# A change to a kernel

A Trainium2 kernel in raw Bass. Each change is traced through the code before it is run; then its result is given, and at the end why.

## The inputs

From the reference program:

~~~python
D_MODEL = 1024
BATCH = 1
SEQ = 256
DEPTH = 2
CTX_LEN = 256
GRID_W = 64
N_MIXERS = 2
N_LAYERS_A = (DEPTH + 1) // 2
N_LAYERS_B = DEPTH // 2
BRANCH_WIDTH = D_MODEL
DA_HEAD_DIM = 64
DA_HEADS = BRANCH_WIDTH // (2 * DA_HEAD_DIM)
DA_QK_WIDTH = DA_HEADS * 2 * DA_HEAD_DIM
DA_IN_WIDTH = 2 * DA_QK_WIDTH + 2 * BRANCH_WIDTH
GQ_HEAD_DIM = 128
GQ_HEADS = BRANCH_WIDTH // GQ_HEAD_DIM
GQ_KV_HEADS = 2
GQ_Q_WIDTH = GQ_HEADS * GQ_HEAD_DIM
GQ_KV_WIDTH = GQ_KV_HEADS * GQ_HEAD_DIM
GQ_IN_WIDTH = GQ_Q_WIDTH + 2 * GQ_KV_WIDTH + BRANCH_WIDTH
ROPE_THETA = 10000.0
Q_BLOCK = 128
NORM_EPS = 1e-6
DEPTH_2 = 1
CHUNK = 64
HEAD_DIM = 64
MIX_WIDTH = D_MODEL
A_WIDTH = MIX_WIDTH // 2
B_WIDTH = MIX_WIDTH - A_WIDTH
A_HEADS = A_WIDTH // HEAD_DIM
B_HEADS = B_WIDTH // HEAD_DIM
KV_LATENT = 128
IDX_HEADS = 4
IDX_DIM = 32
TOPK_MAX = 256
NUM_BUCKETS = 32
MAX_DISTANCE = 128
ROPE_BASE = 10000.0
RMS_EPS = 1e-6
GN_EPS = 1e-5
IN_WIDTH = sum(IN_SIZES)
_drawn_inputs = setup_inputs
def setup_inputs(seed=0):
    out = dict(first_inputs(seed))
    for name, value in second_inputs(seed + 1).items():
        if name != "x":
            out[name + "_2"] = value
    return out
def setup_inputs(seed=0):
    import zlib
    import numpy as np
    out = dict(_drawn_inputs(seed))
    spreads = {}
    factors = {'b_qk_g': 3.729,
     'q_norm_w_2': 8.0,
     'k_norm_w_2': 8.0,
     'kv_norm_w_2': 8.0,
     'rel_bias_2': 14.674,
     'ret_gn_w_2': 103.063,
     'ret_gn_b_2': 93.225,
     'norm2_w_2': 13.773}
    for name, (base, spread) in spreads.items():
        noise = np.random.default_rng([zlib.crc32(name.encode()), seed]).standard_normal(out[name].shape)
        drawn = base * np.exp(spread * noise) if base else spread * noise
        out[name] = __import__('jax').numpy.asarray(drawn.astype(out[name].dtype))
    for name, factor in factors.items():
        out[name] = (out[name] * factor).astype(out[name].dtype)
    return out
~~~

## The kernel

This version passes the check below. Parts that the changes do not touch are left out, as marked.

~~~python
import math
from contextlib import ExitStack
import concourse.bass as bass
from concourse import mybir
F32 = mybir.dt.float32
F32R = mybir.dt.float32r
ALU = mybir.AluOpType
ACTF = mybir.ActivationFunctionType
AX_X = mybir.AxisListType.X
P = 128
D = 1024
KT = D // P
XT = 2
NT = 4
COLS = 512
HALF_KT = 4
RING = 3
RAW = 6
HEADS = 8
# ... lines 20 to 30 left out
FIRST, SECOND = range(HALF_KT), range(HALF_KT, KT)
class Sequence:
    def __init__(self, moved):
        self.moved, self.count, self.last = moved, {}, None
    def note(self, ins, sem):
        self.count[sem.name] = self.count.get(sem.name, 0) + 1
        self.last = (sem, self.count[sem.name])
    def freed(self, ins, name):
        self.last = self.moved(name)
# ... lines 40 to 44 left out
GATE_IN1 = {(1, 0): 0, (2, 1): 1}
# ... lines 46 to 54 left out
    for stage, chunks in (("out0", 2), ("in1", 5), ("out1", 2), ("in2", 6), ("out2", 2)):
# ... lines 56 to 64 left out
    return plan
GEMM_CHUNKS = {"ada0": 4, "in0": 8, "ada0g": 2, "ada1": 6, "out0": 2, "in1": 5, "out1": 2, "in2": 6, "out2": 2}
def gemm_tiles(stage, chunk):
# ... lines 68 to 74 stand in the diff
STEPS0 = [(n // HEADS + XT * light, n % HEADS) for n in range(XT * HEADS) for light in range(2)]
TILES0 = [0, 2, 1, 3]
FEATURE_TILES = {"turn_o0": TILES0, "turn_o1": [0, 1], "turn_o2": [0, 1]}
# ... lines 78 to 80 left out
def banks_plan():
    order = {b: [] for b in range(8)}
    place = {}
    def put(name, bank):
        place[name] = (bank, len(order[bank]))
        order[bank].append(name)
    turn = [0]
    def gemm_unit(stage, c, t):
        put((stage, c, t), turn[0] % 2)
        turn[0] += 1
    def units(stage, chunks):
# ... lines 92 to 94 left out
    def norm(stage, ks=range(KT)):
        for k in ks:
            put((stage, k), 2 + k % 4)
# ... lines 98 to 135 left out
        for s in range(2):
            put(("gate0", s, c), 6 + s)
    to_feature("turn_o0", TILES0[1:])
# ... lines 139 to 144 stand in the diff
    for c in range(2):
        put(("ada1", 4 + c, 0), 6 + c)
        put(("gate1", 0, c), 6 + c)
# ... lines 148 to 197 left out
def block_kernel(nc, a, out):
# ... lines 199 to 202 left out
    place = banks_plan()
    ctx = ExitStack()
    with ctx:
        def sb(name, shape, dt=F32):
            return ctx.enter_context(nc.sbuf_tensor(name, shape, dt))
        def sem(name):
            return ctx.enter_context(nc.semaphore(name))
        xs = sb("xs", [P, NT, D])
        with ExitStack() as parts:
            act_hi = parts.enter_context(nc.sbuf_tensor("act_hi", [P, KT, NT * P], F32R))
            act_lo = parts.enter_context(nc.sbuf_tensor("act_lo", [P, KT, NT * P], F32R))
# ... lines 214 to 221 left out
        zbuf = sb("zbuf", [P, NT, D])
        gate0 = sb("gate0", [P, 2, D])
        sc = sb("sc", [P, 8, COLS])
        ident = sb("ident", [P, P])
# ... lines 226 to 232 left out
        mod = sb("mod", [P, 2, 2, KT, 2])
        zero = sb("zero", [P, 1])
        rope_a = sb("rope_a", [P, 2, XT, 32])
        rope_b = sb("rope_b", [P, 2, XT, 64])
# ... lines 237 to 239 left out
        qk_g = sb("qk_g", [P, 2, P])
# ... lines 241 to 243 left out
        ss = sb("ss", [P, 256])
        ms = sb("ms", [P, 128])
        rstd = sb("rstd", [P, 128])
        half_neg = sb("half_neg", [P, 16])
        nmax = sb("nmax", [P, 2, 2])
# ... lines 249 to 252 left out
        xn = zbuf
# ... lines 254 to 263 left out
        v_flat = vbuf[:].rearrange("p t n -> p (t n)")
# ... lines 265 to 284 left out
        psum = ctx.enter_context(nc.psum_tensor("psum", [P, 8, COLS], F32))
# ... lines 286 to 289 left out
        s_adaused = sem("ada_first_half_used")
        full = [sem(f"bank{b}_full") for b in range(8)]
        free = [sem(f"bank{b}_free") for b in range(8)]
        s_v, s_a, s_g = sem("vector_seq"), sem("scalar_seq"), sem("pool_seq")
        s_cin, s_xin, s_par, s_par1, s_par2 = sem("consts_in"), sem("x_in"), sem("params_in"), sem("ada1_params_in"), sem("block2_in")
        s_cst = sem("cstat_ready")
        s_mod = sem("mod_rows_ready")
        s_silu = sem("silu_exp")
        s_silu_v = sem("silu_cols")
        s_xn, s_h, s_act = sem("xn_ready"), sem("act_hi_ready"), sem("act_ready")
        s_rot, s_attn = sem("rot_ready"), sem("attn_in_ready")
        s_mx, s_ex, s_comb, s_pt = sem("max_ready"), sem("exp_ready"), sem("probs_ready"), sem("probsT_ready")
        s_tanh, s_sq = sem("tanh_ready"), sem("square_sum_ready")
        s_powin, s_powout = sem("mean_ready"), sem("rstd_ready")
        s_tok = sem("gated_ready")
        s_rinv = sem("rinv_ready")
        s_lamin, s_lamout = sem("lambda_sums"), sem("lambda_exps")
        s_toep, s_toepw, s_toepr, s_idx = sem("toep_ready"), sem("toep_written"), sem("toep_read"), sem("idx_relu_ready")
        s_store = sem("stored")
        s_outr = sem("out_ready")
        s_yc = sem("centred")
# ... lines 311 to 316 stand in the diff
        N_CIN = 9
        N_PAR, N_LATE = 3, 9
        mrow0g = gate0[:, 0, :]
        def mod_rows(l, c):
            if l == 0:
                return mrow[:, c * COLS:(c + 1) * COLS]
            return sc[:, 5 + c % 2, :] if c < HALF_KT else mrow0g[:, (c - 4) * COLS:(c - 3) * COLS]
# ... lines 324 to 358 left out
        def w_views(g):
            key = halves[g]
# ... lines 361 to 369 left out
        for g, (stage, c, h) in enumerate(halves):
# ... lines 371 to 376 left out
            else:
                key = (stage, c, 1) if stage == "gu" else (stage, c, gemm_tiles(stage, c)[-1])
# ... lines 379 to 381 left out
        for n, (stage, c, h) in enumerate(loads):
# ... lines 383 to 385 left out
        for n, (stage, c, h) in enumerate(loads):
# ... lines 387 to 389 left out
                firsts += 1
                emptied[n] = (s_adaused, firsts)
            else:
# ... lines 393 to 404 stand in the diff
                if i >= 2:
                    order.append(((f"norm{l + 1}", tiles[i - 2]), 1))
                if i < len(tiles):
                    order.append(((f"post{l}", tiles[i]), 1))
            return order
# ... lines 410 to 416 stand in the diff
                           + [(("ka", t), 1) for t in range(XT)]
                           + [(("gn", t), 8) for t in range(XT)] + [(("norm3", t), 1) for t in range(XT)]):
            pow_at[key] = (len(pows), n, width)
# ... lines 420 to 422 left out
        def bank(name, n=COLS):
# ... lines 424 to 426 left out
        def _(sp):
# ... lines 428 to 484 left out
            for t in range(XT):
                sp.wait_ge(s_outr, 2 * (t + 1))
                sp.dma_start(out[0, t * P:(t + 1) * P, :], xs[:, t, :]).then_inc(s_store, 16)
# ... lines 488 to 490 left out
        def bank_free(name):
            return free[place[name][0]]
        def finished(name):
            b, n = place[name]
            return full[b], n + 1
        def moved(name):
            b, n = place[name]
# ... lines 498 to 503 stand in the diff
            return ("in0", 7, t) if stage == "turn_o0" else ("in2", 5, t) if stage == "turn_o2" else last_unit(before_act[stage])
        def last_unit(stage):
            c = GEMM_CHUNKS[stage] - 1
# ... lines 507 to 517 stand in the diff
        before_act = {"norm0": None, "turn_o0": "in0", "norm1": "out0", "turn_o1": "in1", "norm2": "out1",
                      "turn_o2": "in2", "norm3": "out2"}
        rot_units = ([("turn0", c, t) for c in range(4) for t in range(NT)]
                     + [("turn1", c, t) for c in range(3) for t in gemm_tiles("in1", c)]
                     + [("turn_qb", t) for t in range(XT)]
                     + [("turn_kb", t) for t in range(XT)])
        rot_no = {name: n for n, name in enumerate(rot_units)}
# ... lines 525 to 531 stand in the diff
                    + [("gn", t) for t in range(XT)] + [("norm3", t) for t in range(XT)])
        sq_no = {name: n for n, name in enumerate(sq_order)}
        @block.tensor
        def _(pe):
            def begin(name):
                b, n = place[name]
                if n:
                    pe.wait_ge(free[b], n)
# ... lines 540 to 545 stand in the diff
                    if t == 0:
                        pe.wait_ge(s_act, act_base[src] + k + 1)
                elif src in NORM_COLS:
                    if t == 0:
                        pe.wait_ge(*moved((src, k)))
                elif k % HALF_KT == 0:
                    pe.wait_ge(*moved((src, t, k // HALF_KT)))
            def gemm_unit(stage, c, t, ks=range(KT)):
                name = (stage, c, t)
                o = psum[:, place[name][0], :] if ks[0] else begin(name)
                g0 = half_no[(stage, c, 0)]
                n = half_width(halves[g0])
                for k in ks:
                    h, kk = divmod(k, HALF_KT)
                    if kk == 0:
                        pe.wait_ge(s_wlo, g0 + h + 1)
                    hi, lo = w_views(g0 + h)
                    act_ready(stage, c, t, k)
                    x_hi, x_lo = act_hi[:, k, tile_cols(t)], act_lo[:, k, tile_cols(t)]
                    pe.matmul(o[:, 0:n], x_hi, hi[:, kk, :], start=(k == 0), stop=False)
                    pe.matmul(o[:, 0:n], x_hi, lo[:, kk, :], start=False, stop=False)
                    mm = pe.matmul(o[:, 0:n], x_lo, hi[:, kk, :], start=False, stop=(k == KT - 1))
                    if k == HALF_KT - 1 and t == (gemm_tiles(stage, c)[-1] if stage != "gu" else XT - 1):
                        mm.then_inc(s_wused, 1)
                    elif k == KT - 1:
                        mm.then_inc(bank_full(name), 1)
            def ada_half(stage, c, h):
# ... lines 573 to 582 left out
                for kk in range(HALF_KT):
                    mm = pe.matmul(o[32 * kk:32 * kk + 32, :], cstat[:, h * HALF_KT + kk, :], w[:, kk, :],
                                   start=(h == 0), stop=(h == 1))
                if h:
                    mm.then_inc(bank_full(name), 1)
                elif stage != "ada0":
                    mm.then_inc(s_adaused, 1)
            def mod_columns(l, c):
# ... lines 591 to 594 left out
                for blk in range(HALF_KT):
                    mm = pe.matmul(o[:, 2 * blk:2 * blk + 2], rows[:, blk * P:(blk + 1) * P], sel[:, :, 0],
                                   start=True, stop=True)
                mm.then_inc(bank_full(name), 1)
            def gate_row(l, s, c):
                rows = mod_rows(1, 4 + c) if l else mrow0g[:, c * COLS:(c + 1) * COLS]
                pe.wait_ge(*moved(("ada1", 4 + c, 0) if l else ("ada0g", c, 0)))
                name = (f"gate{l}", s, c)
                o = begin(name)
# ... lines 604 to 615 stand in the diff
                    pe.wait_ge(s_tok, tok_base[stage] + feature_no(stage, t) + 1)
                    for h in parts:
                        o = begin((stage, t, h))
                        for i in range(HALF_KT):
                            k = h * HALF_KT + i
                            mm = pe.transpose(o[:, tile_cols(i)], src[:, t, k * P:(k + 1) * P], ident[:])
                        mm.then_inc(bank_full((stage, t, h)), 1)
            def turn(name, blocks=4):
                pe.wait_ge(s_rot, rot_no[name] + 1)
                o = begin(name)
                for i in range(blocks):
                    mm = pe.transpose(o[:, tile_cols(i)], rot_buf(name)[:, tile_cols(i)], ident[:])
                mm.then_inc(bank_full(name), 1)
            def turn_probs(name, src, blocks):
                o = begin(name)
                for i in range(blocks):
                    mm = pe.transpose(o[:, tile_cols(i)], src[:, tile_cols(i)], ident[:])
                mm.then_inc(bank_full(name), 1)
# ... lines 634 to 665 left out
            units = [(c, t) for c in range(6) for t in range(NT)]
# ... lines 667 to 681 left out
            def values0(p):
# ... lines 683 to 687 left out
                for i in range(blocks):
                    mm = pe.matmul(o[:, 0:P], probs[:, tile_cols(i)], vbuf[:, NT - blocks + i, tile_cols(h)],
                                   start=(i == 0), stop=(i == blocks - 1))
                mm.then_inc(bank_full(("pv0", p)), 1)
# ... lines 692 to 704 left out
            to_feature("turn_o0", [2], zbuf)
            gemm_unit("out0", 0, 0)
            gemm_unit("out0", 0, 2)
            to_feature("turn_o0", [1, 3], zbuf)
            gate_row(0, 0, 0)
            gate_row(0, 1, 0)
            gemm_unit("out0", 0, 1)
# ... lines 712 to 720 stand in the diff
                    gemm_unit("in1", *units[n])
                if n >= 2:
                    turn(("turn1", *units[n - 2]), 4 if units[n - 2][0] < 2 else 2)
# ... lines 724 to 729 stand in the diff
                pe.wait_ge(*moved(("turn1", c, t)))
            def scores1(p):
                t, h = divmod(p, HEADS)
                o = begin(("s1", p))
                pe.matmul(o, qT[:, h, tile_cols(t)], kT[:, h // 4, :], start=True, stop=True).then_inc(bank_full(("s1", p)), 1)
            def values1(p):
                t, h = divmod(p, HEADS)
# ... lines 737 to 739 left out
                for i in range(NT):
                    mm = pe.matmul(o[:, 0:P], probs[:, tile_cols(i)], vbuf[:, i, tile_cols(h // 4)],
                                   start=(i == 0), stop=(i == NT - 1))
                mm.then_inc(bank_full(("pv1", p)), 1)
# ... lines 744 to 767 left out
            for t in range(XT):
                pe.wait_ge(*moved(("in2", 0, t)))
                o = begin(("turn_c", t))
                for i, src in enumerate((lat, iq, ik4)):
                    mm = pe.transpose(o[:, tile_cols(i)], src[:, t, :], ident[:])
# ... lines 773 to 935 left out
        def _(act):
# ... lines 937 to 948 left out
            def run_chunk(stage, c, unit, before_norm=False, ahead=4):
                g0 = half_no[(stage, c, 0)]
                tiles = gemm_tiles(stage, c)
                for t in tiles:
                    if t == tiles[-1] and not before_norm:
                        split_through(g0 + 3)
                    unit(c, t)
                if not before_norm:
                    split_through(g0 + ahead)
# ... lines 958 to 965 left out
            def norm_modulated(stage, l, k0=0, k1=KT):
                for k in range(k0, k1 + 2):
                    if k in (0, HALF_KT) and k < k1:
                        act.wait_ge(s_mod, 2 * l + 1 + k // HALF_KT)
                    if k < k1:
                        act.wait_ge(*finished((stage, k)))
                        if k >= 4:
                            act.wait_ge(s_act, act_base[stage] + k - 3)
                        r = slice(0, XT * P)
                        seq.note(act.activation(sc[:, 4 + k % 4, r], psum[:, place[(stage, k)][0], r], ACTF.Identity,
                                                scale=mod[:, l, 0, k, 0:1], bias=mod[:, l, 1, k, 0:1]).then_inc(s_modx, 1), s_modx)
                    if k == 2 and before_act[stage]:
                        act.wait_ge(*finished(last_unit(before_act[stage])))
                    if k >= k0 + 2:
                        act.wait_ge(*moved((stage, k - 2)))
                        seq.note(act.activation(act_hi[:, k - 2, :], sc[:, 4 + (k - 2) % 4, :], ACTF.Copy).then_inc(s_h, 1), s_h)
            def norm(stage):
                act.wait_ge(*finished(last_unit(before_act[stage])))
                c0, r = NORM_COLS[stage], slice(0, XT * P)
                for k in range(KT):
                    act.wait_ge(*finished((stage, k)))
                    seq.note(act.activation(act_hi[:, k, r], psum[:, place[(stage, k)][0], r], ACTF.Identity,
                                            scale=cols[:, c0 + k:c0 + k + 1], bias=zero[:]).then_inc(s_h, 1), s_h)
# ... lines 989 to 1048 left out
            def exp0(p):
# ... lines 1050 to 1054 left out
                for s in range(2):
                    b = place[("s0", p, s)][0]
                    seq.freed(act.activation(sc[:, 2 * (p % 2) + s, 0:n], psum[:, b, 0:n], ACTF.Exp,
                                                 bias=nmax[:, p % 2, s:s + 1], accum_out=rsum[:, p % 2, s:s + 1]).then_inc(bank_free(("s0", p, s)), 1), ("s0", p, s))
            def out0(p):
# ... lines 1060 to 1063 left out
                n0 = 32 + 8 * t + h
                seq.note(act.activation(vecs[:], psum[:, place[("pv0", p)][0], 0:P], ACTF.Square, scale=r,
                                        accum_out=ss[:, n0:n0 + 1]).then_inc(s_hsq, 1), s_hsq)
# ... lines 1067 to 1091 left out
            out0(NT * HEADS - 1)
            to_feature("turn_o0", [2])
            def out_unit(stage, c, t):
                name = (stage, c, t)
                act.wait_ge(*finished(name))
                ps = psum[:, place[name][0], :]
                if c == 0:
# ... lines 1099 to 1105 stand in the diff
                    seq.note(ins.then_inc(s_psq, 1), s_psq)
            def unit_out0(c, t):
                out_unit("out0", c, t)
                if (c, t) == (0, 2):
                    to_feature("turn_o0", [1, 3])
            def norm_square(stage, t, at):
                act.wait_ge(s_res, at + 1)
                square_sum((stage, t), xs[:, t, :],
# ... lines 1114 to 1129 stand in the diff
            def move_turned1(name):
                _, c, t = name
                if c < 2:
                    move(qT[:, 4 * c:4 * c + 4, tile_cols(t)], name, scale=float(P) ** -0.5)
                else:
                    move(kT[:, 0:2, tile_cols(t)], name, n=256)
            def unit1(c, t):
# ... lines 1137 to 1141 left out
                ps = psum[:, place[name][0], :]
                if n >= 2:
                    act.wait_ge(s_powin, pow_at[("qk1", *units1[n - 2])][0] + 1)
                if c == 2:
                    seq.note(act.activation(vbuf[:, t, 0:256], ps[:, 256:512], ACTF.Copy).then_inc(s_a, 1), s_a)
                w = 4 if c < 2 else 2
                square_sum(("qk1", c, t), ps[:, 0:w * P], sc[:, 5 + n % 2, 0:w * P])
# ... lines 1149 to 1154 stand in the diff
                move_turned1(("turn1", *u))
            def exp1(p):
                act.wait_ge(s_mx, NT * HEADS + p + 1)
# ... lines 1158 to 1164 stand in the diff
            for p in range(XT * HEADS):
                if p + 1 < XT * HEADS:
                    if p >= 1:
# ... lines 1168 to 1188 left out
            def small_parts(t):
                name = ("in2", 0, t)
                ps = psum[:, place[name][0], :]
# ... lines 1192 to 1202 left out
            def latent_parts(t):
# ... lines 1204 to 1206 left out
                seq.note(act.activation(cT[:, tile_cols(t)], tp[:, 0:P], ACTF.Copy,
                                         scale=cols[:, C_KV:C_KV + 1]).then_inc(s_a, 1), s_a)
                seq.note(act.activation(iqT[:, tile_cols(t)], tp[:, P:2 * P], ACTF.Copy).then_inc(s_a, 1), s_a)
                seq.freed(act.activation(ikT[:, tile_cols(t)], tp[:, 2 * P:3 * P], ACTF.Copy).then_inc(bank_free(nm), 1), nm)
            def index_relus(t):
                for i in range(4):
                    nm = ("idx", t, i)
                    act.wait_ge(*finished(nm))
                    seq.freed(act.activation(relus[:, t, i, :], psum[:, place[nm][0], 0:256], ACTF.Relu,
                                             scale=32.0 ** -0.5).then_inc(bank_free(nm), 1), nm)
# ... lines 1217 to 1343 left out
        def _(dve):
# ... lines 1345 to 1355 left out
            def run_chunk(stage, c, unit, before_norm=False, ahead=4):
                g0 = half_no[(stage, c, 0)]
                tiles = gemm_tiles(stage, c)
                for t in tiles:
                    if t == tiles[-1] and not before_norm:
                        split_through(g0 + 3)
                    unit(c, t)
                if not before_norm:
                    split_through(g0 + ahead)
            def free_bank(name):
                dve.wait_ge(*seq.last)
                seq.freed(dve.tensor_copy(ss[0:1, 255:256], psum[0:1, place[name][0], 0:1]).then_inc(bank_free(name), 1), name)
            def mean_power(key, sums, width, scale, eps=EPS):
                i, n, w = pow_at[key]
                assert i == seq.count.get(s_powin.name, 0) and w == width, key
                seq.note(dve.tensor_scalar(ms[:, n:n + w], sums, scale, eps, ALU.mult, ALU.add).then_inc(s_powin, 1), s_powin)
            def rs(key):
                i, n, w = pow_at[key]
                dve.wait_ge(s_powout, i + 1)
                return rstd[:, n:n + w]
            def squares(name):
# ... lines 1377 to 1387 stand in the diff
                for k in range(k0, k1 + 2):
                    if k < k1:
                        dve.wait_ge(s_modx, act_base[stage] + k + 1)
                        r = slice(XT * P, NT * P)
                        seq.freed(dve.tensor_scalar(sc[:, 4 + k % 4, r], psum[:, place[(stage, k)][0], r], mod[:, l, 0, k, 1:2],
                                                    mod[:, l, 1, k, 1:2], ALU.mult, ALU.add).then_inc(bank_free((stage, k)), 1), (stage, k))
                    if k >= k0 + 2:
                        dve.wait_ge(s_h, h_base[stage] + k - 1)
                        seq.note(dve.tensor_tensor(act_lo[:, k - 2, :], sc[:, 4 + (k - 2) % 4, :], act_hi[:, k - 2, :].bitcast(F32),
                                                    ALU.subtract).then_inc(s_act, 1), s_act)
            def norm_lo(stage):
                c0, r = NORM_COLS[stage], slice(0, XT * P)
                for k in range(KT):
                    dve.wait_ge(s_h, h_base[stage] + k + 1)
                    seq.freed(dve.scalar_tensor_tensor(out=act_lo[:, k, r], in0=psum[:, place[(stage, k)][0], r],
                                                       scalar=cols[:, c0 + k:c0 + k + 1], in1=act_hi[:, k, r].bitcast(F32),
                                                       op0=ALU.mult, op1=ALU.subtract).then_inc(bank_free((stage, k)), 1), (stage, k))
            def to_feature(stage, tiles, parts=(0, 1)):
                for t in tiles:
                    dve.wait_ge(*finished(features_used(stage, t)))
                    for h in parts:
                        name = (stage, t, h)
                        dve.wait_ge(s_h, h_base[stage] + 2 * feature_no(stage, t) + h + 1)
                        ps = psum[:, place[name][0], :].rearrange("p (k n) -> p k n", k=HALF_KT)
                        r = slice(h * HALF_KT, (h + 1) * HALF_KT)
                        lo, hi = act_lo[:, r, tile_cols(t)], act_hi[:, r, tile_cols(t)].bitcast(F32)
                        if stage == "turn_o0":
                            ins = dve.scalar_tensor_tensor(out=lo, in0=ps, scalar=cols[:, C_SUB:C_SUB + 1], in1=hi,
                                                           op0=ALU.mult, op1=ALU.subtract)
                        else:
                            ins = dve.tensor_tensor(lo, ps, hi, ALU.subtract)
                        seq.freed(ins.then_inc(bank_free(name), 1), name)
            def rope(src, table, heads, half, dst, src_name=None, on_done=None):
# ... lines 1421 to 1433 stand in the diff
                    seq.note(ins.then_inc(s_v, 1), s_v)
                dve.wait_ge(*seq.last)
                seq.note(dve.tensor_tensor(o[:, :, 0, :], ta[:, :, 0, :], tb[:, :, 0, :], ALU.subtract).then_inc(s_v, 1), s_v)
                seq.note(dve.tensor_tensor(o[:, :, 1, :], ta[:, :, 1, :], tb[:, :, 1, :], ALU.add).then_inc(s_rot, 1), s_rot)
# ... lines 1438 to 1443 left out
            seq.note(dve.scalar_tensor_tensor(out=silu_t[:, 1, :], in0=silu_t[:, 1, :], scalar=1.0,
                                               in1=silu_t[:, 0, :], op0=ALU.add, op1=ALU.mult).then_inc(s_v, 1), s_v)
            dve.wait_ge(*seq.last)
            seq.note(dve.tensor_scalar(vecs[0:16, :], silu_t[:, 1, :], 0.5, None, ALU.mult).then_inc(s_silu_v, 1), s_silu_v)
            seq.note(dve.tensor_scalar(ident_r[:], ident[:], 1.0, None, ALU.mult).then_inc(s_v, 1), s_v)
            dve.wait_ge(*finished(("cols",)))
            seq.freed(dve.tensor_copy(cols[:, 0:N_COLS], psum[:, place[("cols",)][0], 0:N_COLS]).then_inc(bank_free(("cols",)), 1), ("cols",))
# ... lines 1451 to 1463 left out
            def mod_sums(l, c):
# ... lines 1465 to 1468 left out
                ps = psum[:, place[nm][0], 0:8].rearrange("p (k s) -> p k s", s=2)
# ... lines 1470 to 1579 left out
            def gates1(c):
                nm = ("gate1", 0, c)
                r = slice(c * COLS, (c + 1) * COLS)
                dve.wait_ge(*finished(nm))
                seq.freed(dve.tensor_tensor(gate1[:, r], psum[:, place[nm][0], :], k_flat[:, D + c * COLS:D + (c + 1) * COLS],
                                            ALU.add).then_inc(bank_free(nm), 1), nm)
                dve.wait_ge(*seq.last)
                seq.note(dve.tensor_tensor(gate1[:, r], gate1[:, r], k_flat[:, 2 * D + c * COLS:2 * D + (c + 1) * COLS], ALU.mult)
                         .then_inc(s_v, 1), s_v)
# ... lines 1589 to 1599 left out
            def post_mean(l, t):
                stage = f"out{l}"
                gate = gate1 if l else gate0[:, t // XT, :]
                dve.wait_ge(*moved((stage, 0, t)))
                seq.note(dve.tensor_tensor(y_tok[:, t, 0:COLS], y_tok[:, t, 0:COLS], gate[:, 0:COLS], ALU.mult).then_inc(s_v, 1), s_v)
                name = (stage, 1, t)
                dve.wait_ge(s_psq, l * NT + gemm_tiles(stage, 1).index(t) + 1)
                n0 = ss_post[(stage, t)]
                seq.note(dve.tensor_tensor(ss[:, n0:n0 + 1], ss[:, n0:n0 + 1], ss[:, n0 + 1:n0 + 2], ALU.add).then_inc(s_v, 1), s_v)
                dve.wait_ge(*seq.last)
                mean_power((f"post{l}", t), ss[:, n0:n0 + 1], 1, 1.0 / D)
                seq.freed(dve.tensor_tensor(y_tok[:, t, COLS:D], psum[:, place[name][0], :], gate[:, COLS:D],
                                            ALU.mult).then_inc(bank_free(name), 1), name)
            def residual(l, t):
                dve.wait_ge(*seq.last)
                seq.note(dve.scalar_tensor_tensor(out=xs[:, t, :], in0=y_tok[:, t, :], scalar=rs((f"post{l}", t)),
                                                   in1=xs[:, t, :], op0=ALU.mult, op1=ALU.add).then_inc(s_res, 1), s_res)
            def norm_mean(stage, t):
                squares((stage, t))
                n0 = ss_norm[(stage, t)]
                mean_power((stage, t), ss[:, n0:n0 + 1], 1, 1.0 / D)
            def normed(stage, t):
                seq.note(dve.tensor_scalar(xn[:, t, :], xs[:, t, :], rs((stage, t)), None, ALU.mult).then_inc(s_xn, 1), s_xn)
            def residual_steps(l, tiles, i):
                stage = f"norm{l + 1}"
                if 1 <= i <= len(tiles):
                    residual(l, tiles[i - 1])
                if i >= 2:
                    norm_mean(stage, tiles[i - 2])
                if i < len(tiles):
# ... lines 1630 to 1647 stand in the diff
                n, w = unit_no[(c, t)], 4 if c < 2 else 2
                name = ("in1", c, t)
                key = ("qk1", c, t)
                squares(key)
                n0 = 80 + 4 * n
                dve.wait_ge(*seq.last)
                seq.note(dve.tensor_reduce(ss[:, n0:n0 + w], sc[:, 5 + n % 2, 0:w * P].rearrange("p (h d) -> p h d", d=P),
# ... lines 1655 to 1673 stand in the diff
                    gates1(GATE_IN1[units1[n - 1]])
            for c in range(3):
                run_chunk("in1", c, unit1, ahead=4 if c else 3)
            def max1(p):
                dve.wait_ge(*finished(("s1", p)))
# ... lines 1679 to 1685 stand in the diff
                seq.freed(dve.tensor_scalar(qT[:, h, tile_cols(t)], psum[:, 7, 0:P], rinv[:, p % 2, 0:1], None,
                                                ALU.mult).then_inc(bank_free(("pv1", p)), 1), ("pv1", p))
            z_units1 = [(c, t) for c in (3, 4) for t in range(XT)]
# ... lines 1689 to 1719 left out
            seq.note(dve.tensor_copy(toep, psum[0:HEADS, place[("bias",)][0], :]).then_inc(s_toep, 1), s_toep)
# ... lines 1721 to 1731 left out
            def query_means(t):
                squares(("qa", t))
                n0 = 120 + 8 * t
# ... lines 1735 to 1987 left out
    half = 32
# ... lines 1989 to 2007 left out
def kernel(**inputs):
# ... lines 2009 to 2017 left out
    for key, v in arrays.items():
        args[key[3:]] = nc.dram_tensor(key, v.shape, mybir.dt.from_np(v.dtype), kind="ExternalInput").ap()
# ... lines 2020 to 2023 left out
~~~

## The check

Each version is built for the chip and then run in the instruction-level simulator with its race detector on. The run must end, and the outputs must be finite and agree with the reference within bounds. A version can fail by a data race, a semaphore race, a deadlock, NaN or inf, wrong values, a read of memory that it has not written, or a refusal by the build. The simulator fills memory that was never written with NaN and refuses most reads of bytes that still belong to an earlier tile. The race detector takes semaphore waits and drains, with what follows from them, as order. Queue order serves between TensorE's matmuls and transposes, except in the row-tile case below; on another engine it does not order a compute instruction's write after an earlier compute instruction's read, whatever the distance. It also counts as data races, when nothing orders them, two engines on one PSUM bank and 32-partition quadrant, reads included; two matmuls from different row tiles of one tiling mode into one bank and quadrant; and two Pool instructions in which different Q7 cores both read or both write the same 16 partitions, the cores being counted from each operand's start partition. A wait on an engine's compute instruction covers its earlier compute instructions. Most reads of SBUF or PSUM bytes last written under another tensor's name are refused, padding included.

## Change 1, to the kernel above

~~~diff
--- before.py
+++ after.py
@@ -68,7 +68,7 @@
     if stage.startswith("ada"):
         return [0]
     if stage == "out0":
-        return TILES0
+        return [0, 1, 2, 3] if chunk else TILES0
     if stage == "in0" or (stage, chunk) == ("in1", 2):
         return [0, 1, 2, 3]
     return [0, 1]
@@ -139,6 +139,8 @@
     units("out0", range(2))
     norm("norm1")
     units("in1", range(3))
+    for k in range(KT):
+        put(("norm1c", k), 4 + k % 2)
     for c in range(3):
         for t in gemm_tiles("in1", c):
             put(("turn1", c, t), 2 + t)
@@ -311,6 +313,7 @@
         s_half = sem("minus_half")
         s_modx, s_psq = sem("x_modulated"), sem("product_square_sum_ready")
         s_mark, s_onehot = sem("taken_ready"), sem("onehot_in")
+        s_xn1 = sem("xn1_ready")
         s_late, s_ka = sem("late_params_in"), sem("keys_normed")
         s_hsq = sem("head_square_sum_ready")
         s_res, s_yret = sem("residual_ready"), sem("retention_head_done")
@@ -393,12 +396,12 @@
                 b, at = place[(stage, c, 0)]
                 emptied[n] = (full[b], at + 1)
         act_base, n = {}, 0
-        for stage, count in (("norm0", 8), ("turn_o0", 8), ("norm1", 8), ("turn_o1", 4), ("norm2", 8),
+        for stage, count in (("norm0", 8), ("turn_o0", 8), ("norm1", 8), ("norm1c", 8), ("turn_o1", 4), ("norm2", 8),
                              ("turn_o2", 4), ("norm3", 8), ("hidden", 2 * FFN_STEPS)):
             act_base[stage] = n
             n += count
-        xn_base = {"norm0": 0, "norm1": 4, "norm2": 8, "norm3": 10}
-        norm_tiles = {"norm0": NT, "norm1": NT, "norm2": XT, "norm3": XT}
+        xn_base = {"norm0": 0, "norm2": 4, "norm3": 6}
+        norm_tiles = {"norm0": range(NT), "norm1": range(XT), "norm1c": range(XT, NT), "norm2": range(XT), "norm3": range(XT)}
         def residual_pows(l, tiles):
             order = []
             for i in range(len(tiles) + 2):
@@ -410,7 +413,8 @@
         pows, pow_at, n = [], {}, 0
         for key, width in ([(("norm0", t), 1) for t in range(NT)]
                            + [(("sub", t), 8) for t in TILES0]
-                           + residual_pows(0, TILES0)
+                           + [((name, t), 1) for pair in ((0, 1), (1, 2)) for t in range(2 * pair[0], 2 * pair[1])
+                              for name in ("post0", "norm1")]
                            + [(("qk1", c, t), 4 if c < 2 else 2) for c in range(3) for t in gemm_tiles("in1", c)]
                            + residual_pows(1, range(XT))
                            + [(("lat", t), 1) for t in range(XT)] + [(("qa", t), 8) for t in range(XT)]
@@ -498,6 +502,12 @@
             return free[b], n + 1
         def tile_cols(t, n=1):
             return slice(t * P, (t + n) * P)
+        def features1(stage, k):
+            return sc[:, 4 + k % 4, 0:XT * P] if stage == "norm1" else v_flat[:, 2048 + XT * P * (k % 4):2048 + XT * P * (k % 4 + 1)]
+        def query_rstd(p):
+            t, h = divmod(p, HEADS)
+            n0 = pow_at[("qk1", h // 4, t)][1] + h % 4
+            return rstd[:, n0:n0 + 1]
         def feature_no(stage, t):
             return FEATURE_TILES[stage].index(t)
         def features_used(stage, t):
@@ -507,11 +517,11 @@
             return (stage, c, gemm_tiles(stage, c)[-1])
         NORM_COLS = {"norm2": C_N1, "norm3": C_N2}
         h_base, n = {}, 0
-        for stage, count in (("norm0", 8), ("turn_o0", 8), ("norm1", 8), ("turn_o1", 4), ("norm2", 8),
+        for stage, count in (("norm0", 8), ("turn_o0", 8), ("norm1", 8), ("norm1c", 8), ("turn_o1", 4), ("norm2", 8),
                              ("turn_o2", 4), ("norm3", 8), ("hidden", 2 * FFN_STEPS)):
             h_base[stage] = n
             n += count
-        act_base = {"norm0": 0, "norm1": 8}
+        act_base = {"norm0": 0, "norm1": 8, "norm1c": 16}
         act_of = {"in0": "norm0", "out0": "turn_o0", "in1": "norm1", "out1": "turn_o1", "in2": "norm2",
                   "out2": "turn_o2", "gu": "norm3"}
         tok_base = {"turn_o0": 0, "turn_o1": NT, "turn_o2": NT + XT}
@@ -525,7 +535,7 @@
         def rot_buf(name):
             return sc[:, rot_no[name] % 3, :]
         z_first0, z_first1 = half_no[("in0", 6, 0)], half_no[("in1", 3, 0)]
-        sq_order = ([("norm0", t) for t in range(NT)] + [("norm1", t) for t in TILES0]
+        sq_order = ([("norm0", t) for t in range(NT)] + [("norm1", t) for t in range(NT)]
                     + [("qk1", c, t) for c in range(3) for t in gemm_tiles("in1", c)]
                     + [("norm2", t) for t in range(XT)] + [("lat", t) for t in range(XT)]
                     + [("qa", t) for t in range(XT)] + [("ka", t) for t in range(XT)]
@@ -540,6 +550,8 @@
                 return psum[:, b, :]
             def act_ready(stage, c, t, k):
                 src = act_of[stage]
+                if (stage, c, t, k) == ("in1", 2, XT, 0):
+                    pe.wait_ge(s_act, act_base["norm1c"] + KT)
                 if c:
                     return
                 if src in act_base:
@@ -604,12 +616,15 @@
                 pe.matmul(o, sel[:, s, :], rows,
                           start=True, stop=True).then_inc(bank_full(name), 1)
             def norm(stage, ks=range(KT)):
-                for t in range(norm_tiles[stage]):
-                    pe.wait_ge(s_xn, xn_base[stage] + t + 1)
+                tiles = norm_tiles[stage]
+                if stage in ("norm1", "norm1c"):
+                    pe.wait_ge(s_xn1, tiles[-1] + 1)
+                else:
+                    pe.wait_ge(s_xn, xn_base[stage] + len(tiles))
                 for k in ks:
                     o = begin((stage, k))
-                    for t in range(norm_tiles[stage]):
-                        mm = pe.transpose(o[:, tile_cols(t)], xn[:, t, k * P:(k + 1) * P], ident[:])
+                    for t in tiles:
+                        mm = pe.transpose(o[:, tile_cols(t - tiles[0])], xn[:, t, k * P:(k + 1) * P], ident[:])
                     mm.then_inc(bank_full((stage, k)), 1)
             def to_feature(stage, tiles, src, parts=(0, 1)):
                 for t in tiles:
@@ -712,9 +727,14 @@
             gemm_unit("out0", 0, 3)
             gate_row(0, 0, 1)
             gate_row(0, 1, 1)
-            for t in TILES0:
-                gemm_unit("out0", 1, t)
-            norm("norm1")
+            gemm_unit("out0", 1, 0)
+            gemm_unit("out0", 1, 1)
+            gemm_unit("out0", 1, 2, FIRST)
+            gemm_unit("out0", 1, 3, FIRST)
+            gemm_unit("out0", 1, 2, SECOND)
+            norm("norm1", FIRST)
+            gemm_unit("out0", 1, 3, SECOND)
+            norm("norm1", SECOND)
             units = [(c, t) for c in range(3) for t in gemm_tiles("in1", c)]
             for n in range(len(units) + 2):
                 if n < len(units):
@@ -724,6 +744,8 @@
                 if n < len(units) and units[n] in BESIDE_IN1:
                     for h in range(2):
                         ada_half("ada1", BESIDE_IN1[units[n]], h)
+                if n < len(units) and units[n][0] == 1:
+                    norm("norm1c", (FIRST, SECOND)[units[n][1]])
                 if n < len(units) and units[n] in GATE_IN1:
                     gate_row(1, 0, GATE_IN1[units[n]])
             for c, t in units:
@@ -1099,7 +1121,7 @@
                     seq.note(act.activation(y_tok[:, t, 0:COLS], ps, ACTF.Copy).then_inc(s_a, 1), s_a)
                 act.wait_ge(*seq.last)
                 n0 = ss_post[(stage, t)]
-                ins = act.activation(sc[:, 7, :], ps, ACTF.Square, accum_out=ss[:, n0 + c:n0 + c + 1])
+                ins = act.activation(zbuf[:, NT - 1, 0:COLS], ps, ACTF.Square, accum_out=ss[:, n0 + c:n0 + c + 1])
                 if c == 0:
                     seq.freed(ins.then_inc(bank_free(name), 1), name)
                 else:
@@ -1114,16 +1136,40 @@
                            sc[:, 2 * (t % 2):2 * (t % 2) + 2, :].rearrange("p a n -> p (a n)"),
                            ss[:, ss_norm[(stage, t)]:ss_norm[(stage, t)] + 1])
             run_chunk("out0", 0, unit_out0)
-            def unit_last0(c, t):
-                out_unit("out0", c, t)
-                i = TILES0.index(t)
-                if i >= 2:
-                    norm_square("norm1", TILES0[i - 2], i - 2)
-            run_chunk("out0", 1, unit_last0, before_norm=True)
-            norm_square("norm1", TILES0[NT - 2], NT - 2)
+            def normed1(t):
+                act.wait_ge(s_powout, pow_at[("norm1", t)][0] + 1)
+                n0 = pow_at[("norm1", t)][1]
+                act.activation(xn[:, t, :], xs[:, t, :], ACTF.Copy, scale=rstd[:, n0:n0 + 1]).then_inc(s_xn1, 1)
+            def modulated1(stage, k):
+                s, last = (0, ("out0", 1, 1)) if stage == "norm1" else (1, ("out0", 1, 3))
+                act.wait_ge(s_mod, 3 + k // HALF_KT)
+                act.wait_ge(*finished(last))
+                act.wait_ge(*finished((stage, k)))
+                ps = psum[:, place[(stage, k)][0], 0:XT * P]
+                scale, bias = mod[:, 1, 0, k, s:s + 1], mod[:, 1, 1, k, s:s + 1]
+                seq.note(act.activation(act_hi[:, k, XT * P * s:XT * P * (s + 1)], ps, ACTF.Identity, scale=scale,
+                                        bias=bias).then_inc(s_h, 1), s_h)
+                if k >= 4:
+                    act.wait_ge(s_act, act_base[stage] + k - 3)
+                seq.freed(act.activation(features1(stage, k), ps, ACTF.Identity, scale=scale, bias=bias)
+                          .then_inc(bank_free((stage, k)), 1), (stage, k))
+            out_unit("out0", 1, 0)
+            norm_square("norm1", 0, 0)
+            out_unit("out0", 1, 1)
+            normed1(0)
+            norm_square("norm1", 1, 1)
+            normed1(1)
             split_through(half_no[("in1", 0, 0)] + 1)
-            norm_square("norm1", TILES0[NT - 1], NT - 1)
-            norm_modulated("norm1", 1)
+            out_unit("out0", 1, 2)
+            for k in FIRST:
+                modulated1("norm1", k)
+            out_unit("out0", 1, 3)
+            for k in SECOND:
+                modulated1("norm1", k)
+            norm_square("norm1", 2, 2)
+            norm_square("norm1", 3, 3)
+            normed1(2)
+            normed1(3)
             split_through(half_no[("in1", 0, 0)] + 2)
             units1 = [(c, t) for c in range(3) for t in gemm_tiles("in1", c)]
             unit_no = {u: n for n, u in enumerate(units1)}
@@ -1149,6 +1195,9 @@
                 if n and units1[n - 1] in BESIDE_IN1:
                     part = BESIDE_IN1[units1[n - 1]]
                     move(mod_rows(1, part), ("ada1", part, 0))
+                if c == 1:
+                    for k in (FIRST, SECOND)[t]:
+                        modulated1("norm1c", k)
             for c in range(3):
                 run_chunk("in1", c, unit1, ahead=4 if c else 3)
             for u in units1[-2:]:
@@ -1158,7 +1207,7 @@
                 if p >= 2:
                     act.wait_ge(*finished(("t1", p - 2)))
                 b = place[("s1", p)][0]
-                seq.freed(act.activation(sc[:, p % 2, :], psum[:, b, :], ACTF.Exp, bias=nmax[:, p % 2, 0:1],
+                seq.freed(act.activation(sc[:, p % 2, :], psum[:, b, :], ACTF.Exp, scale=query_rstd(p), bias=nmax[:, p % 2, 0:1],
                                              accum_out=rsum[:, p % 2, 0:1]).then_inc(bank_free(("s1", p)), 1), ("s1", p))
             exp1(0)
             z_units1 = [(c, t) for c in (3, 4) for t in range(XT)]
@@ -1377,11 +1426,11 @@
                 dve.wait_ge(s_sq, sq_no[name] + 1)
             def norm_in(stage):
                 tiles = norm_tiles[stage]
-                for t in range(tiles):
+                for t in tiles:
                     squares((stage, t))
                     n0 = ss_norm[(stage, t)]
                     mean_power((stage, t), ss[:, n0:n0 + 1], 1, 1.0 / D)
-                for t in range(tiles):
+                for t in tiles:
                     assert seq.count.get(s_xn.name, 0) == xn_base[stage] + t
                     seq.note(dve.tensor_scalar(xn[:, t, :], xs[:, t, :], rs((stage, t)), None, ALU.mult).then_inc(s_xn, 1), s_xn)
             def norm_lo_modulated(stage, l, k0=0, k1=KT):
@@ -1421,13 +1470,17 @@
                 def v(ap):
                     return ap[:, 0:heads * 2 * half].rearrange("p (h s d) -> p h s d", h=heads, s=2)
                 cos, sin = table
-                full_cos = cos.unsqueeze(1).unsqueeze(1).broadcast_to((P, heads, 2, half))
-                one_sin = sin.unsqueeze(1).broadcast_to((P, heads, half))
+                if len(cos.shape) == 3:
+                    full_cos = cos.unsqueeze(1).broadcast_to((P, heads, 2, half))
+                    sins = [sin[:, s].unsqueeze(1).broadcast_to((P, heads, half)) for s in range(2)]
+                else:
+                    full_cos = cos.unsqueeze(1).unsqueeze(1).broadcast_to((P, heads, 2, half))
+                    sins = [sin.unsqueeze(1).broadcast_to((P, heads, half))] * 2
                 x, ta, tb, o = v(src), v(sc[:, 3, :]), v(sc[:, 4, :]), v(dst)
                 dve.wait_ge(*seq.last)
                 seq.note(dve.tensor_tensor(ta, x, full_cos, ALU.mult).then_inc(s_v, 1), s_v)
-                seq.note(dve.tensor_tensor(tb[:, :, 0, :], x[:, :, 1, :], one_sin, ALU.mult).then_inc(s_v, 1), s_v)
-                ins = dve.tensor_tensor(tb[:, :, 1, :], x[:, :, 0, :], one_sin, ALU.mult)
+                seq.note(dve.tensor_tensor(tb[:, :, 0, :], x[:, :, 1, :], sins[0], ALU.mult).then_inc(s_v, 1), s_v)
+                ins = dve.tensor_tensor(tb[:, :, 1, :], x[:, :, 0, :], sins[1], ALU.mult)
                 if src_name:
                     seq.freed(ins.then_inc(bank_free(src_name), 1), src_name)
                 else:
@@ -1630,18 +1683,35 @@
                     post_mean(l, tiles[i])
                 if i >= 2:
                     normed(stage, tiles[i - 2])
-            def unit_out0(c, t):
-                if c == 1:
-                    residual_steps(0, TILES0, TILES0.index(t))
+            def lo1(stage, k):
+                s = 0 if stage == "norm1" else 1
+                r = slice(XT * P * s, XT * P * (s + 1))
+                dve.wait_ge(*moved((stage, k)))
+                seq.note(dve.tensor_tensor(act_lo[:, k, r], features1(stage, k), act_hi[:, k, r].bitcast(F32),
+                                            ALU.subtract).then_inc(s_act, 1), s_act)
             gates0(0)
-            run_chunk("out0", 0, unit_out0)
+            run_chunk("out0", 0, lambda c, t: None)
             gates0(1)
-            run_chunk("out0", 1, unit_out0, before_norm=True)
-            residual_steps(0, TILES0, NT)
-            residual_steps(0, TILES0, NT + 1)
+            for t in range(XT):
+                post_mean(0, t)
+                residual(0, t)
+                norm_mean("norm1", t)
             split_through(half_no[("in1", 0, 0)] + 1)
-            norm_lo_modulated("norm1", 1)
+            post_mean(0, 2)
+            residual(0, 2)
+            for k in range(KT):
+                lo1("norm1", k)
+            norm_mean("norm1", 2)
+            post_mean(0, 3)
+            residual(0, 3)
+            norm_mean("norm1", 3)
             split_through(half_no[("in1", 0, 0)] + 2)
+            rope_q = sc[:, 7, :].rearrange("p (w t s d) -> p w t s d", w=2, t=XT, s=2)
+            for w in range(2):
+                for s in range(2):
+                    g = qk_g[:, 0, 64 * (s ^ w):64 * (s ^ w) + 64]
+                    seq.note(dve.tensor_tensor(rope_q[:, w, :, s, :], rope_b[:, w], g.unsqueeze(1).broadcast_to((P, XT, 64)),
+                                               ALU.mult).then_inc(s_v, 1), s_v)
             units1 = [(c, t) for c in range(3) for t in gemm_tiles("in1", c)]
             unit_no = {u: n for n, u in enumerate(units1)}
             def unit1(c, t):
@@ -1655,19 +1725,27 @@
                                             AX_X, ALU.add).then_inc(s_v, 1), s_v)
                 dve.wait_ge(*seq.last)
                 mean_power(key, ss[:, n0:n0 + w], w, 1.0 / P)
+                if c == 1:
+                    for k in (FIRST, SECOND)[t]:
+                        lo1("norm1c", k)
                 nm = ("turn1", c, t)
                 rot_free(nm)
-                r, buf = rs(key), sc[:, 7, :] if t < XT else rot_buf(nm)
+                if c < 2:
+                    rope(psum[:, place[name][0], :], (rope_q[:, 0, t], rope_q[:, 1, t]), w, 64, rot_buf(nm), name)
+                    if n and units1[n - 1] in GATE_IN1:
+                        gates1(GATE_IN1[units1[n - 1]])
+                    return
+                r, buf = rs(key), sc[:, 5 + n % 2, w * P:2 * w * P] if t < XT else rot_buf(nm)
                 for h in range(w):
                     ins = dve.scalar_tensor_tensor(out=buf[:, tile_cols(h)], in0=psum[:, place[name][0], tile_cols(h)],
-                                                   scalar=r[:, h:h + 1], in1=qk_g[:, 0 if c < 2 else 1, :],
+                                                   scalar=r[:, h:h + 1], in1=qk_g[:, 1, :],
                                                    op0=ALU.mult, op1=ALU.mult)
                     if h == w - 1:
                         seq.freed(ins.then_inc(bank_free(name), 1), name)
                     else:
                         seq.note(ins.then_inc(s_v, 1), s_v)
                 if t < XT:
-                    rope(sc[:, 7, :], (rope_b[:, 0, t, :], rope_b[:, 1, t, :]), w, 64, rot_buf(nm))
+                    rope(buf, (rope_b[:, 0, t, :], rope_b[:, 1, t, :]), w, 64, rot_buf(nm))
                 else:
                     seq.note(dve.memset(ss[0:1, 255:256], 0.0).then_inc(s_rot, 1), s_rot)
                 if n and units1[n - 1] in GATE_IN1:
@@ -1679,7 +1757,10 @@
                 b = place[("s1", p)][0]
                 if p >= 2:
                     dve.wait_ge(*moved(("s1", p - 2)))
-                seq.note(dve.tensor_reduce(nmax[:, p % 2, 0:1], psum[:, b, :], AX_X, ALU.max, negate=True).then_inc(s_mx, 1), s_mx)
+                m = nmax[:, p % 2, 0:1]
+                seq.note(dve.tensor_reduce(m, psum[:, b, :], AX_X, ALU.max, negate=True).then_inc(s_v, 1), s_v)
+                dve.wait_ge(*seq.last)
+                seq.note(dve.tensor_scalar(m, m, query_rstd(p), None, ALU.mult).then_inc(s_mx, 1), s_mx)
             def out1(p):
                 t, h = divmod(p, HEADS)
                 dve.wait_ge(*finished(("pv1", p)))
~~~

### Trace

1. The hunks in order.
- `gemm_tiles`: out0 chunk 1 becomes 0,1,2,3; chunk 0 keeps TILES0 = [0,2,1,3].
- `banks_plan`: eight `norm1c` entries on banks 4 and 5.
- New semaphore `s_xn1`; `act_base`, `h_base`, `xn_base`, `norm_tiles` gain or re-base entries.
- `pows` is reordered for post0/norm1. `features1`, `query_rstd` and a new `sq_order` are added.
- PE: `act_ready` for ("in1", 2, 2, 0), `norm` over ranges, out0 chunk 1 split, `norm1c` in the in1 loop.
- ACT: the Square output of `out_unit` moves from `sc[:, 7, :]` to `zbuf[:, NT - 1, 0:COLS]`; `normed1` and `modulated1` are added; exp1 gets a scale.
- DVE: `rope` tables per half, `lo1`, the out0 sequence, `rope_q` in sc row 7, unit1 without rstd for c < 2, max1 in two instructions.

2. Pow order. `((0, 1), (1, 2))` with `range(2 * pair[0], 2 * pair[1])` gives t = 0,1 and then 2,3, so the list is post0 0, norm1 0, post0 1, norm1 1, post0 2, norm1 2, post0 3, norm1 3. DVE issues post_mean 0, norm_mean 0, post_mean 1, norm_mean 1, post_mean 2, norm_mean 2 (after the lo1 loop), post_mean 3, norm_mean 3. The orders match, so the assert in `mean_power` holds. The `sq_order` entries norm1 0..3 match ACT's norm_square calls 0,1,2,3.

3. Does `s_xn1` count right? normed1(0) and normed1(1) raise it to 2, and PE's `norm("norm1")` waits `tiles[-1] + 1` = 2. normed1(2) and normed1(3) raise it to 4, and norm1c waits 4. One engine makes every increment. For norm2, `xn_base` is 4: norm0 alone made four s_xn increments, since norm1 no longer uses it. norm3 is 4 + 2 = 6. The counts agree.

4. Can PE, ACT and DVE lock up around norm1? PE issues out0 (1,0), (1,1), the first halves of (1,2) and (1,3), the second half of (1,2), then norm1 FIRST. ACT reaches normed1(1) after out_unit(1,1) and the pows of tiles 0 and 1; DVE supplies the means for those from post_mean and norm_mean 0 and 1. ACT then does out_unit(1,2), whose matmuls come before norm1 FIRST on PE, and modulated1 k=0..3, which needs finished(out0,1,1) and norm1 k. k=4 waits s_act ≥ 8+1, made by lo1 k=0. DVE needs post_mean(2) before lo1, which rests on out_unit(1,2). ACT's out_unit(1,3) needs PE's SECOND part of tile 3, issued after norm1 FIRST on banks 2..5. No cycle appears in the printed lines.

5. act_hi and act_lo overwrite. norm1 writes columns 0:256 after `finished(("out0", 1, 1))`; out0 tiles 0 and 1 have then been read through chunk 1, for PE matmuls complete in program order. norm1c writes 256:512 after finished(out0,1,3). Columns 256:512 are read by in1 only for c=2, t=2,3, guarded by s_act ≥ 16+8 = 24. lo1 makes 8 increments for each stage, so the values match.

6. Rope algebra. w=0 gives cos·g[s]. w=1, s=0 gives sin·g[second half], used with x[:, :, 1, :]; w=1, s=1 gives sin·g[first half], used with x[:, :, 0, :]. Both are right. rstd goes in at exp through `scale=query_rstd(p)`, and the maximum is multiplied by the same positive value. exp(r·s − r·max) is consistent. rope_q lives in sc row 7, written after lo1 k=7 of norm1 on DVE, the last reader of features1 row 7. Unit1's squares use rows 5 and 6, and ta/tb use rows 3 and 4. lo1 in the DVE c=1 units reads `v_flat`, not sc.

7. The moved Square output: who else owns `zbuf[:, 3, 0:512]` then? ACT runs out_unit for both chunks with this one destination. For chunk 0 the order is t = 0, 2, 1, 3. Before that ACT has `to_feature("turn_o0", [2])` and then `run_chunk("out0", 0, unit_out0)`. The first call is out_unit("out0", 0, 0), which waits `finished(("out0", 0, 0))` and then issues the Square into zbuf tile 3.

8. PE's order is `to_feature("turn_o0", [2], zbuf)`, `gemm_unit("out0", 0, 0)`, `gemm_unit("out0", 0, 2)`, and then `to_feature("turn_o0", [1, 3], zbuf)`. The last reads `src[:, t, k * P:(k + 1) * P]`; for t=3, h=0 and k=0..3 that is `zbuf[:, 3, 0:512]`, exactly the bytes the Square writes. These are the gated token values of tile 3, not yet transposed. ACT's to_feature([1, 3]) comes only after out_unit(0,2), so two Square writes are issued before ACT sees that transpose.

9. Does any wait put the PE read first? finished(out0,0,0) covers PE only up to the gemm of tile 0, and that of (0,2) only up to its own gemm; the tile-3 transposes lie later. Nothing on ACT's side waits for ("turn_o0", 3, 0) before those writes. The reverse, a write ordered before the read, could follow only if the turn_o0 banks force tile 3 to await tile 1's evacuation; that bank list is left out. Even so, the transposes would take squares as activations.

10. The producer side. Tile 3's gated data is announced by s_tok count 4, as FEATURE_TILES is [0,2,1,3]. Before gemm out0 (0,0), the printed PE line is the wait for tile 2, count 2. Count 4 is waited for only in the later [1, 3] call. No printed wait orders the tile-3 gating write before ACT's Square, so that pair is open too. The gating lines themselves are left out.

11. The old destination, sc row 7, was separate scratch. In chunk 1 the new one is harmless: the turn_o0 transposes are then past, and normed1(3) rewrites tile 3 only after out_unit(1,3) on the same engine, with waits on later results between. The fault lies in chunk 0.

12. `features1` for norm1c uses v_flat 2048..3071. lo1 k reads and modulated1 k+4 writes behind `s_act ≥ 16 + k + 1` counted for k, which closes reuse. Whether y_tok overlaps those columns stands in lines left out.

13. Weighing. The counts, order and algebra of the rest hold where printed. The Square of out0 chunk 0 writes zbuf tile 3 while its gated values still await transposition, with no wait ordering PE's read before it. The forecast is a data race between ACT's write and PE's transpose read (or the gating write). Wrong values would be the outcome if hidden bank waits happen to order both pairs.

Verdict before the run: it fails with a data race (chance of passing: 4 in 100).

### Result

The version failed with a data race.

~~~text
RaceCondition: Single-core race (core 0)
READ(zbuf) without proper synchronization with prior op WRITE(zbuf) which is Activation instruction #250, but this READ is only synchronized with Activation instructions through #248.
Prior Instruction I-5437 : ACT Activation wait:S[scalar_seq]>=1 out=[dt.float32@zbuf_set+3072:[[4096, 128], [1, 512]], dt.float32@ss_set+12:[[256, 128], [1, 1]]] in=[dt.float32@psum_set:[[4096, 128], [1, 512]], 0, 1, 0] func=ActivationFunctionType.Square  update:S[bank0_free]++1
Current Instruction I-7064 : DVE TensorScalarPtr wait:S[mean_ready]>=8 out=[dt.float32@zbuf_set+3072:[[4096, 128], [1, 128]]] in=[dt.float32@qT_set+384:[[4096, 128], [1, 128]], dt.float32@rstd_set+28:[[128, 128], [1, 1]], dt.float32@zbuf_set+3072:[[4096, 128], [1, 128]]] op0=AluOpType.mult reverse0=False op1=AluOpType.mult reverse1=False apply_transpose=False is_tensor_scalar_addr=False is_scalar_tensor_tensor=True is_tensor_tensor_scan=False negate_second_output=False  update:S[vector_seq]++1
~~~

## Trying a fix

Steps 7 and 10 found it. I-5437 is ACT's chunk-0 Square (#250) into `zbuf`; I-7064, the gating of tile 3, reads those bytes with ACT ordered only through #248. Only out0 chunk 1 needs row 7 spared, so every other call should regain `sc[:, 7, :]`.

~~~diff
--- before.py
+++ after.py
@@ -1122,5 +1122,6 @@
                 act.wait_ge(*seq.last)
                 n0 = ss_post[(stage, t)]
-                ins = act.activation(zbuf[:, NT - 1, 0:COLS], ps, ACTF.Square, accum_out=ss[:, n0 + c:n0 + c + 1])
+                squared = zbuf[:, NT - 1, 0:COLS] if (stage, c) == ("out0", 1) else sc[:, 7, :]
+                ins = act.activation(squared, ps, ACTF.Square, accum_out=ss[:, n0 + c:n0 + c + 1])
                 if c == 0:
                     seq.freed(ins.then_inc(bank_free(name), 1), name)
~~~

Chunk 0 and the later stages write the scratch row of the passing kernel. Chunk 1 starts on ACT after the wait for out0 (0, 3), whose matmuls follow the tile-3 transposes, and these follow s_tok count 4; both gating and transposes are therefore ordered. Row 7 next receives norm1 features, and `rope_q` only after DVE waits past lo1. No count changes. The remaining risk is a second fault in the norm1c or rope parts, hidden so far, especially in left-out aliases. Chance of passing: 77 in 100.

The patched version passed the check.

The run confirms the cause and shows chunk 1's write to `zbuf` to be ordered; the patched version was not run on a chip. The patch cures the fault. It gives up the zbuf destination outside out0 chunk 1. The failing run bears this out for chunk 0 of out0; no run showed that the later stages need it. By the printed lines `out_unit("out0", 1, 3)` alone follows `modulated1("norm1", 3)`, which fills row 7. An exception for that call alone was not run, and no printed wait would order a Square of (1, 2) in row 7 before that fill.

## Why change 1 failed

The deciding rule is in the check: between two engines, semaphore waits and drains, with what follows from them, give order. The Trainium skill's overview page likewise calls unsynchronised access to one memory a real hazard. Before the change no wait was needed, since the Square wrote a separate row. A chip could be harmed: unless the Square lands after both DVE's scaling and PE's transposes of tile 3, squares replace live values.

The trace in hindsight. Steps 7 to 10 decided it: step 7 found the moved destination, and step 10 found the reported engine pair, ACT's Square against DVE's gating of tile 3.

Step 13 ranks PE's transpose first and says "its gated values still await transposition"; step 8 likewise calls the bytes gated already. In the message the victim is earlier: the bytes still await DVE's own scaling read, before that tile is fully gated. Step 10 names the gating's write, while the message names the read of the same bytes by that instruction.

Step 10 rested partly on the gating lines that are left out, and step 9 left the turn_o0 bank list open; the result settles the first. The patched version settles for the check step 12's doubt about y_tok and step 11's claim that chunk 1 is harmless.

To carry over. When a discarded elementwise output is redirected into a buffer, check for every call of the helper whether the live values in the bytes it overwrites have had their last read, even where they belong to another tile than the one being computed, and which order proves it.
